# A change to a kernel

A Trainium2 kernel in raw Bass. Each change is traced through the code before it is run; then its result is given, and at the end why.

## The inputs

From the reference program:

~~~python
D_MODEL = 2048
BATCH = 1
SEQ = 256
DEPTH = 2
N_MIXERS = 2
EPS = 1e-6
CHUNK = 128
GMLP_WIDTH = D_MODEL
GMLP_GROUP = 128
GMLP_GROUPS = GMLP_WIDTH // GMLP_GROUP
HEAD_DIM = 128
HEADS_PER_GROUP = D_MODEL // 256
DILATION_CONFIGS = ((128, 1), (512, 4), (2048, 16))
N_DIL = len(DILATION_CONFIGS)
ATTN_WIDTH = HEADS_PER_GROUP * HEAD_DIM
QKV_WIDTH = 3 * N_DIL * ATTN_WIDTH
ROT_DIM = HEAD_DIM // 4
ROPE_THETA = 500000.0
FFN_DIM = 5632
CONV_WIDTH = 3
kernel_name = "hybrid_gmlp_dilated_attn_convffn"
_drawn_inputs = setup_inputs
def setup_inputs(seed: int = 0) -> dict:
    key = jax.random.key(seed)
    ks = jax.random.split(key, 24)
    n_a = (DEPTH + 1) // 2
    n_b = DEPTH // 2
    f32 = jnp.float32
    def dense(k, shape, fan_in):
        return jax.random.normal(k, shape, f32) * (fan_in ** -0.5)
    def gain(k, shape):
        return 1.0 + 0.02 * jax.random.normal(k, shape, f32)
    return {
        "x": jax.random.normal(ks[0], (BATCH, SEQ, D_MODEL), f32),
        "a_ln": gain(ks[1], (n_a, D_MODEL)),
        "a_w_in": dense(ks[2], (n_a, D_MODEL, 2 * GMLP_WIDTH), D_MODEL),
        "a_sgu_ln_g": gain(ks[3], (n_a, GMLP_WIDTH)),
        "a_sgu_ln_b": 0.02 * jax.random.normal(ks[4], (n_a, GMLP_WIDTH), f32),
        "a_w_s": dense(ks[5], (n_a, GMLP_GROUPS, CHUNK, CHUNK), CHUNK),
        "a_b_s": gain(ks[6], (n_a, GMLP_GROUPS, CHUNK)),
        "a_w_out": dense(ks[7], (n_a, GMLP_WIDTH, D_MODEL), GMLP_WIDTH),
        "b_ln": gain(ks[8], (n_b, D_MODEL)),
        "b_w_qkv": dense(ks[9], (n_b, D_MODEL, QKV_WIDTH), D_MODEL),
        "b_w_o": dense(ks[10], (n_b, ATTN_WIDTH, D_MODEL), ATTN_WIDTH),
        "ffn_ln": gain(ks[11], (DEPTH, D_MODEL)),
        "ffn_w_gate": dense(ks[12], (DEPTH, D_MODEL, FFN_DIM), D_MODEL),
        "ffn_w_up": dense(ks[13], (DEPTH, D_MODEL, FFN_DIM), D_MODEL),
        "ffn_conv_w": dense(ks[14], (DEPTH, CONV_WIDTH, FFN_DIM), CONV_WIDTH),
        "ffn_conv_b": 0.02 * jax.random.normal(ks[15], (DEPTH, FFN_DIM), f32),
        "ffn_w_down": dense(ks[16], (DEPTH, FFN_DIM, D_MODEL), FFN_DIM),
        "final_ln": gain(ks[17], (D_MODEL,)),
    }
def setup_inputs(seed=0):
    import zlib
    import numpy as np
    out = dict(_drawn_inputs(seed))
    spreads = {}
    factors = {'a_ln': 3.035,
     'a_sgu_ln_g': 7.091,
     'a_sgu_ln_b': 6.998,
     'a_b_s': 4.583,
     'b_ln': 8.0,
     'ffn_ln': 3.277,
     'ffn_conv_b': 4.669,
     'final_ln': 2.82}
    for name, (base, spread) in spreads.items():
        noise = np.random.default_rng([zlib.crc32(name.encode()), seed]).standard_normal(out[name].shape)
        drawn = base * np.exp(spread * noise) if base else spread * noise
        out[name] = __import__('jax').numpy.asarray(drawn.astype(out[name].dtype))
    for name, factor in factors.items():
        out[name] = (out[name] * factor).astype(out[name].dtype)
    return out
~~~

## The kernel

This version passes the check below. Parts that the changes do not touch are left out, as marked.

~~~python
from contextlib import ExitStack
import numpy as np
import concourse.bass as bass
from concourse import mybir
F32 = mybir.dt.float32
F32R = mybir.dt.float32r
BF16 = mybir.dt.bfloat16
ACT = mybir.ActivationFunctionType
ALU = mybir.AluOpType
AX_X = mybir.AxisListType.X
P = 128
S = 256
D = 2048
KT = D // P
FFN = 5632
FB = FFN // P
HEADS = 8
GROUPS = 3
E = 128
CHUNK = 128
EPS = 1e-6
ROT = E // 4
# ... lines 23 to 26 left out
UT = 8
# ... lines 28 to 31 left out
U_U = U_V + KT * KT // UT
# ... lines 33 to 35 left out
U_QKV = U_D0 + KT * FB // UT
V_TILES = 4
V_BLOCKS = HEADS * GROUPS // V_TILES
V_UNITS = V_TILES * KT // UT
HEAD_UNITS = 2 * GROUPS * KT // UT
U_HEADS = U_QKV + (V_BLOCKS - 1) * V_UNITS
U_VLAST = U_HEADS + HEADS * HEAD_UNITS
U_WO = U_VLAST + V_UNITS
U_F1 = U_WO + KT * HEADS // UT
# ... lines 45 to 51 left out
HEAD_PAIRS = GROUPS
P_WO = P_QKV + HEADS * HEAD_PAIRS
# ... lines 54 to 61 left out
COLS = 4 * P
BLOCKS = D // COLS
# ... lines 64 to 70 left out
SKEW = 32
LINE = 256
# ... lines 73 to 75 left out
FIRST_KT = UT // 2
# ... lines 77 to 96 left out
Q0 = S + (GROUPS - 1) * P
SC = 2 * Q0
# ... lines 99 to 102 left out
def trunk(nc, w_stream, x_t, gain_d, vecs_d, ln_row, ws_t, bs_row, mask_d, rope_d, fin_row, out):
    with ExitStack() as ctx:
        def sb(name, shape, dt=F32):
            return ctx.enter_context(nc.sbuf_tensor(name, shape, dt))
        def sem(name):
            return ctx.enter_context(nc.semaphore(name))
# ... lines 109 to 111 left out
        w_hi = [sb(f"w_hi{i}", [P, UC + LINE // 4], F32R) for i in range(RING)]
        w_lo = [sb(f"w_lo{i}", [P, UC + LINE // 4], F32R) for i in range(RING)]
# ... lines 114 to 116 left out
        arena_bytes = FB * row + LINE
        sb("moving", [P, (KT + FB) * 2 * S + (SKEW + LINE) // 4])
# ... lines 119 to 148 left out
        fin_rinv = sb("fin_rinv", [P, 2])
        def place(name, at, shape, dt=F32):
            assert at + int(np.prod(shape[1:])) * 4 <= arena_bytes
            return nc.alloc_sbuf_tensor_at(name, shape, dt, offset=arena_at + at)
        hid = place("hid", LINE - SKEW, [P, FB, 2 * S], F32R)
        BLK = S * 4
        V = place("V", 0, [P, 2, D])
        U = place("U", KT * BLK, [P, KT, S])
        GX = place("GX", 2 * KT * BLK, [P, KT, 2 * S], F32R)
        at = 4 * KT * BLK
        WS = place("WS", at, [P, KT, P])
        BS = place("BS", at + 8 * BLK, [P, KT, P])
        v_junk = place("v_junk", 2 * KT * BLK, [P, D // 2])
        ln_gain = place("ln_gain", 3 * KT * BLK, [P, D])
        ln_bias = place("ln_bias", 3 * KT * BLK + D * 4, [P, D])
        warm_r = place("warm_r", 2 * KT * BLK, [P, 2 * S], F32R)
        warm_b = place("warm_b", 2 * KT * BLK + 2 * BLK, [P, 2 * S], BF16)
        OX = place("OX", 0, [P, HEADS, 2 * S], F32R)
        at = HEADS * 2 * BLK
        QK = [place(f"QK{i}", at + i * 6 * BLK, [P, GROUPS, 2, S]) for i in range(2)]
        at += 12 * BLK
        VA = place("VA", at, [P, 2, HEADS * GROUPS * E])
        at += 2 * HEADS * GROUPS * E * 4
        swap = place("swap", at, [P, 2, S])
# ... lines 173 to 179 stand in the diff
                    for i in range(2)] + [place("down_tok2", at - 4 * SC * 4, [P, 2, COLS])]
# ... lines 181 to 186 stand in the diff
        acc = [ctx.enter_context(nc.psum_tensor(f"acc{i}", [P, 2, 2 * S], F32)) for i in range(2)]
        sc_ps = ctx.enter_context(nc.psum_tensor("sc_ps", [P, 3, 512], F32))
        sc_flat = sc_ps[:, :, :].rearrange("p b c -> p (b c)")
        misc = ctx.enter_context(nc.psum_tensor("misc", [P, 512], F32))
        v_acc = [acc[0], acc[1], sc_ps, acc[1]]
        mix_ps = [sc_ps[:, 2, 0:S], misc[:, 0:S]]
        out_ps = [sc_ps[:, 2, 0:S], misc[:, 0:S]]
        score_parts = ((0, Q0, 0), (Q0, SC, Q0))
        turned = [sc_ps[:, 0, :], sc_ps[:, 1, :], sc_ps[:, 2, :], misc[:, :]]
        raw_landed = [sem(f"raw_landed{i}") for i in range(RING)]
        raw_half = [sem(f"raw_half{i}") for i in range(HALVED)]
        hi_half = sem("hi_half")
# ... lines 199 to 207 left out
        out_written = sem("out_written")
# ... lines 209 to 243 left out
        gx_hi = sem("gx_hi")
        gx_ready = sem("gx_ready")
        tap2 = sem("tap2")
        tap1 = sem("tap1")
        tap0 = sem("tap0")
        silued = sem("silued")
        hid_made = sem("hid_made")
        hid_hi = sem("hid_hi")
        hid_ready = sem("hid_ready")
        swapped = sem("swapped")
        rope_sin = sem("rope_sin")
# ... lines 255 to 260 stand in the diff
        maxed = sem("maxed")
        exped = sem("exped")
        rsum_inv = sem("rsum_inv")
        normed = sem("normed")
        p_turned = sem("p_turned")
        pt_ready = sem("pt_ready")
        attended = sem("attended")
        o_hi = sem("o_hi")
        o_ready = sem("o_ready")
        down_copied = sem("down_copied")
        down_turned = sem("down_turned")
        h_to_turn = sem("h_to_turn")
# ... lines 273 to 282 left out
        y_out_dve = [sem(f"y_out_dve{t}") for t in range(2)]
        y_out_act = [sem(f"y_out_act{t}") for t in range(2)]
# ... lines 285 to 289 left out
            return ap.rearrange("p (a b) -> p a b", a=4)
        def vec(c):
            return vecs[:, c:c + 1]
        def placed(tiles, slot, u, a=0, b=UC):
            at = SKEW // 4 if u < U_U or U_QKV <= u < U_HEADS or U_VLAST <= u < U_WO else 0
            return tiles[slot][:, at + a:at + b]
        def by_chunk(ap):
            return ap.rearrange("p g (n t) -> p g n t", n=2)
        def mixed_of(g):
            return V[:, :, P * g:P * (g + 1)]
        def mixed_pair(j):
            return V[:, :, 2 * P * j:2 * P * (j + 1)].rearrange("p n (g t) -> p g n t", g=2)
# ... lines 302 to 307 stand in the diff
        @block.sync
        def _(sp):
            def load(u, q, slot):
                sp.dma_start(raw[slot][:, :], w_stream[u, :, :]).then_inc(raw_landed[slot], 16)
            def load_x(i):
                sp.dma_start(h[:, 2 * i:2 * i + 2, :], x_t[:, 2 * i:2 * i + 2, :]).then_inc(x_landed[i], 16)
            for u in range(RING):
                if u in X_UNITS:
                    load_x(X_UNITS.index(u))
                if u < HALVED:
                    sp.dma_start(raw[u][:, 0:UC // 2], w_stream[u, :, 0:UC // 2]).then_inc(raw_half[u], 16)
                    sp.dma_start(raw[u][:, UC // 2:UC], w_stream[u, :, UC // 2:UC]).then_inc(raw_landed[u], 16)
                else:
                    load(u, 0, u)
            for u in range(RING, OPENING):
                if u in X_UNITS:
                    load_x(X_UNITS.index(u))
                sp.wait_ge(lo_ready, u + 1 - RING)
                load(u, u // RING, u % RING)
            sp.dma_start(vecs[:, :], vecs_d).then_inc(vecs_landed, 16)
            with sp.Fori(OPENING // RING, UNITS // RING) as q:
# ... lines 329 to 347 stand in the diff
            nc.gpsimd.memset(eps[:, :], EPS).then_inc(cleared, 1)
            nc.gpsimd.memset(gu[:, :, 0:2], 0.0).then_inc(cleared, 1)
            nc.gpsimd.memset(ident[:, :], 0.0).then_inc(cleared, 1)
            pool.wait_ge(cleared, 4)
            nc.gpsimd.affine_select(out=ident[:, :], in_=ident[:, :], compare_op=ALU.not_equal, fill=1.0,
                                    base=0, pattern=[[-1, P]], channel_multiplier=1).then_inc(ident_set, 1)
            def norm_sums(n, pairs):
                pool.wait_ge(ms_ready, n)
                nc.gpsimd.memset(ssum[:, :], 0.0).then_inc(ss_clear, 1)
                pool.wait_ge(ss_clear, n + 1)
                with pool.Fori(0, pairs) as i:
                    pool.wait_ge(squared, pairs * (n - 1) + 1 + i)
# ... lines 360 to 376 left out
            for j in range(KT // 2 - 1):
                pool.wait_ge(gelued, P_U + j + 1)
                pool.wait_ge(mix_ready, 2 * j + 2)
                nc.gpsimd.tensor_tensor(by_chunk(U[:, 2 * j:2 * j + 2, :]), by_chunk(U[:, 2 * j:2 * j + 2, :]),
                                        mixed_pair(j), ALU.mult).then_inc(gated, 1)
# ... lines 382 to 391 left out
        def _(act):
            def split_step(first, s, rounds=0):
# ... lines 394 to 397 left out
                nc.scalar.activation(placed(w_hi, slot, c), raw[slot][:, :], ACT.Copy).then_inc(hi_ready, 1)
            def settled():
                act.wait_ge(vecs_landed, 16)
            def high_copy(pair, s, done):
                act.wait_ge(units_done, done)
                nc.scalar.activation(hc[:, :, :], acc[s][:, :, 0:S], ACT.Copy).then_inc(hcopied, 1)
            def square_pair(n, pr):
                nc.scalar.activation(sq[:, :, :], h[:, pair_of(pr), :], ACT.Square).then_inc(squared, 1)
            def norm_pair(n, pr):
                wait_pos(act, ss_added, NORM_PAIRS * n + pr)
                settled()
                for b in range(2):
# ... lines 410 to 412 left out
                    nc.scalar.activation(to, source, ACT.Copy,
# ... lines 414 to 419 left out
            def v_evac(c, t):
                act.wait_ge(units_done, U_V + V_DONE[c])
                act.wait_ge(tok_rinv_ready, 1)
                nc.scalar.activation(V[:, t, COLS * c:COLS * (c + 1)], v_acc[c][:, t, :], ACT.Gelu_apprx_tanh,
                                     scale=tok_rinv[:, t:t + 1], accum_out=v_rows[:, t, c:c + 1]).then_inc(v_gelued, 1)
            def v_square(n):
                t, half = n // 2, n % 2
                act.wait_ge(v_shift_ready, 1)
                wait_pos(act, v_squared, n)
                nc.scalar.activation(v_junk[:, :], V[:, t, D // 2 * half:D // 2 * (half + 1)], ACT.Square,
                                     bias=v_shift[:, t:t + 1], accum_out=v_squares[:, t, half:half + 1])\
# ... lines 431 to 442 left out
            def down_copy(c):
# ... lines 444 to 446 left out
                for t in range(2):
                    nc.scalar.activation(down_of(c)[:, t, :], acc[c % 2][:, t, :], ACT.Copy).then_inc(down_copied, 1)
            def h_turn(n):
# ... lines 450 to 452 left out
                nc.scalar.activation(h[:, 2 * n:2 * n + 2, :].rearrange("p a b -> p (a b)"), turned[n % 4], ACT.Copy)\
# ... lines 454 to 460 left out
            def y_out(t):
                act.wait_ge(y_biased, 1)
                act.wait_ge(y_squared, 2 * BLOCKS - 1 + t)
                nc.scalar.activation(fin_std[:, t:t + 1], y_rows[:, t, BLOCKS - 1:BLOCKS], ACT.Sqrt,
                                     bias=y_bias[:, t:t + 1], scale=1.0 / D).then_inc(fin_rms[t], 1)
                act.wait_ge(fin_rinv_ready[t], 1)
                for c in (1, 2):
                    at = Z[:, t, COLS * c:COLS * (c + 1)]
                    nc.scalar.activation(at, at, ACT.Copy, scale=fin_rinv[:, t:t + 1]).then_inc(y_out_act[t], 1)
            def ffn_evac(layer, pair, j, stage, s, done):
# ... lines 471 to 484 left out
                if stage == 3:
                    act.wait_ge(hid_made, f + 1)
                    settled()
                    nc.scalar.activation(hid[:, j, 0:S], hidden[:, :], ACT.Copy).then_inc(hid_hi, 1)
# ... lines 489 to 532 left out
            nc.scalar.activation(std[:, 0:1], eps[:, :], ACT.Copy).then_inc(rms_ready, 1)
            act.wait_ge(gain_landed, 16)
            def x_high(kt):
                act.wait_ge(x_landed[kt // 2], 16)
                nc.scalar.activation(X[:, kt, 0:S], h[:, kt, :], ACT.Copy, scale=gain[:, kt:kt + 1]).then_inc(x_hi, 1)
# ... lines 538 to 541 left out
            for u in range(HALVED):
                act.wait_ge(raw_half[u], 16)
                nc.scalar.activation(placed(w_hi, u, u, 0, UC // 2), raw[u][:, 0:UC // 2], ACT.Copy).then_inc(hi_half, 1)
# ... lines 545 to 547 left out
                nc.scalar.activation(placed(w_hi, u, u, UC // 2, UC), raw[u][:, UC // 2:UC], ACT.Copy).then_inc(hi_ready, 1)
# ... lines 549 to 570 left out
            for k in range(4, KT * KT // UT + 4):
# ... lines 572 to 576 left out
                if k == 8:
                    act.wait_ge(v_var_ready, 1)
                    act.wait_ge(cleared, 4)
                    nc.scalar.activation(v_std[:, :], v_var[:, :], ACT.Sqrt, bias=eps[:, :], scale=1.0 / D)\
                        .then_inc(v_std_ready, 1)
                for jg in range(NORM_PAIRS):
                    if k == gx_step(jg):
                        act.wait_ge(gated, jg + 1)
                        act.wait_ge(v_normed, 2 * BLOCKS)
                        nc.scalar.activation(GX[:, pair_of(jg), 0:S], U[:, pair_of(jg), :], ACT.Copy).then_inc(gx_hi, 1)
# ... lines 587 to 597 left out
            def va_evac(b, done):
                act.wait_ge(units_done, done)
                act.wait_ge(tok_rinv_ready, 2)
                nc.scalar.activation(VA[:, 0, COLS * b:COLS * (b + 1)], acc[b % 2][:, 0, :], ACT.Copy,
                                     scale=tok_rinv[:, 0:1]).then_inc(va_ready[0], 1)
            def evac(h_, m, stage):
                pair, par = P_QKV + HEAD_PAIRS * h_ + m, h_ % 2
                if stage == 0:
                    act.wait_ge(units_done, U_HEADS + HEAD_UNITS * h_ + 4 * (m + 1))
                    act.wait_ge(pair_summed, pair)
                    nc.scalar.activation(hc[:, :, :], acc[(pair - P_QKV + 1) % 2][:, :, 0:S], ACT.Copy).then_inc(hcopied, 1)
                if stage == 1:
                    gi = GROUPS * h_ + m
                    act.wait_ge(pair_taken, pair + 1 - ADDED_QKV)
                    act.wait_ge(swap_clear, 1)
                    wait_pos(act, roped, gi)
                    nc.scalar.activation(swap[0:HALF, :, :], QK[par][2 * HALF:3 * HALF, m, :, :], ACT.Copy)\
# ... lines 615 to 620 stand in the diff
                    nc.scalar.activation(sm[:, a:b], sm[:, a:b], ACT.Exp, bias=nmax[:, t:t + 1],
# ... lines 622 to 629 stand in the diff
                nc.scalar.activation(by_parity(OX[:, h_, 0:S]), parities(out_ps[h_ % 2]), ACT.Copy).then_inc(o_hi, 1)
            def head_step(h_, t):
                last = h_ - 1
                if last >= 0:
                    if t in (0, 1):
                        evac(last, GROUPS - 1, t)
                    if t == 0 and 0 < last < HEADS - 1:
                        head_out(last - 1)
                    if t == 4:
                        softmax_exp(last)
                    if t == (8 if h_ < HEADS else 7):
# ... lines 641 to 646 stand in the diff
                    rms(2)
                    nc.scalar.activation(tok_std[:, :], misc[:, S:S + 2], ACT.Sqrt, bias=eps[:, :]).then_inc(tok_rms, 1)
                if s == V_UNITS + 1 or s > V_UNITS and s % V_UNITS == 0:
                    va_evac(s // V_UNITS - 1, U_QKV + s // V_UNITS * V_UNITS)
            for h_ in range(HEADS):
                for t in range(HEAD_UNITS):
                    split_step(U_HEADS + HEAD_UNITS * h_, t)
                    if h_ == 0 and t == 0:
                        va_evac(V_BLOCKS - 2, U_HEADS)
                    head_step(h_, t)
            for t in range(V_UNITS):
                split_step(U_VLAST, t)
# ... lines 659 to 664 stand in the diff
            head_out(last)
            with act.Fori(0, 4) as i:
                for s in range(2, 6):
                    c = s // 2 - 1
                    split_step(U_WO, s, rounds=i)
                    if s % 2:
                        residual(3, P_WO + 2 * i + c, 2 * i + c)
            for s in range(2, 4):
                split_step(U_F1, s)
            ffn(1, U_F1, P_F1, U_D1, P_D1)
            last_down()
        @block.vector
        def _(dve):
            def split_step(first, s, rounds=0):
# ... lines 679 to 681 left out
                nc.vector.tensor_tensor(placed(w_lo, slot, c), raw[slot][:, :], placed(w_hi, slot, c), ALU.subtract)\
# ... lines 683 to 694 left out
            def x_low(n, pr):
                for b in range(2):
# ... lines 697 to 700 left out
                    nc.vector.scalar_tensor_tensor(to, source, vecs[:, one(GAINS[n] + 2 * pr + b)], high,
                                                   ALU.mult, ALU.subtract).then_inc(x_ready, 1)
            def take_pair(pair):
                dve.wait_ge(pair_summed, pair + 1)
                nc.vector.tensor_tensor(gu[:, :, 2:S + 2], tsum[:, :, :], over(rinv, 2), ALU.mult)\
# ... lines 706 to 717 left out
            def ffn_evac(layer, pair, j, stage, s):
# ... lines 719 to 722 left out
                if stage == 1:
                    dve.wait_ge(tap2, f + 1)
                    nc.vector.scalar_tensor_tensor(conv[:, :], gu[:, 0, 1:S + 1], vecs[:, one(cv + FB + j)], conv[:, :],
                                                   ALU.mult, ALU.add).then_inc(tap1, 1)
                    dve.wait_ge(tap1, f + 1)
                    nc.vector.scalar_tensor_tensor(conv[:, :], gu[:, 0, 0:S], vecs[:, one(cv + j)], conv[:, :],
                                                   ALU.mult, ALU.add).then_inc(tap0, 1)
                if stage == 2:
                    dve.wait_ge(silued, f + 1)
                    dve.wait_ge(hid_ready, f + 1)
                    nc.vector.tensor_tensor(hidden[:, :], act_g[:, :], gu[:, 1, 2:S + 2], ALU.mult)\
                        .then_inc(hid_made, 1)
                if stage == 3:
                    dve.wait_ge(hid_hi, f + 1)
                    nc.vector.tensor_tensor(hid[:, j, S:2 * S], hidden[:, :], hid[:, j, 0:S], ALU.subtract)\
# ... lines 738 to 766 left out
                    dve.wait_ge(units_done, U_D1 + LAST_UNITS * (c + 1))
                else:
                    dve.wait_ge(first_half_done, 1)
                dve.wait_ge(h_turned, NORM_PAIRS)
                nc.vector.tensor_tensor(turned_h(t, c), by_tile(acc[c % 2][:, t, :]), turned_h(t, c), ALU.add)\
                    .then_inc(y_added, 1)
            def y_gain(c, t):
                dve.wait_ge(fin_landed, 16)
                dve.wait_ge(y_added, 2 * c + t + 1)
                nc.vector.tensor_tensor(by_tile(Z[:, t, COLS * c:COLS * (c + 1)]), turned_h(t, c),
                                        by_tile(fin_gain[:, COLS * c:COLS * (c + 1)]), ALU.mult).then_inc(y_gained, 1)
            def y_out(t):
# ... lines 779 to 790 stand in the diff
                        split_step(U_D1, s)
                    if s >= LAST_UNITS:
                        c, k = s // LAST_UNITS - 1, s % LAST_UNITS
                        if k < 2:
                            y_add(c, k)
                        elif k < 4:
                            y_gain(c, k - 2)
                    if s == BLOCKS * LAST_UNITS - 3:
                        dve.wait_ge(y_squared, 2 * (BLOCKS - 1))
                        nc.vector.reduce_sum(y_part[:, :], y_rows[:, :, 0:BLOCKS - 1], AX_X).then_inc(y_parted, 1)
                        dve.wait_ge(y_parted, 1)
                        nc.vector.tensor_scalar(y_bias[:, :], y_part[:, :], 1.0 / D, EPS, ALU.mult, ALU.add)\
# ... lines 803 to 810 left out
            def first_low(kt):
                dve.wait_ge(x_hi, kt + 1)
                nc.vector.scalar_tensor_tensor(X[:, kt, S:2 * S], h[:, kt, :], gain[:, kt:kt + 1], X[:, kt, 0:S],
                                               ALU.mult, ALU.subtract).then_inc(x_ready, 1)
# ... lines 815 to 822 left out
            for u in range(HALVED):
                dve.wait_ge(hi_half, u + 1)
                nc.vector.tensor_tensor(placed(w_lo, u, u, 0, UC // 2), raw[u][:, 0:UC // 2], placed(w_hi, u, u, 0, UC // 2),
                                        ALU.subtract).then_inc(lo_half, 1)
# ... lines 827 to 829 left out
                nc.vector.tensor_tensor(placed(w_lo, u, u, UC // 2, UC), raw[u][:, UC // 2:UC],
                                        placed(w_hi, u, u, UC // 2, UC), ALU.subtract).then_inc(lo_ready, 1)
# ... lines 832 to 838 left out
            for s in range(OPENING - AHEAD, BLOCKS * BLOCK_UNITS + 4):
# ... lines 840 to 846 left out
                if s == BLOCKS * BLOCK_UNITS + 2:
# ... lines 848 to 850 left out
                    nc.vector.tensor_scalar(v_shift[:, :], v_sum[:, :], -1.0 / D, None, ALU.mult).then_inc(v_shift_ready, 1)
            def v_norm(c, t):
                at = V[:, t, COLS * c:COLS * (c + 1)]
                dve.wait_ge(ln_landed, 32)
                nc.vector.scalar_tensor_tensor(at, at, v_shift[:, t:t + 1], ln_gain[:, COLS * c:COLS * (c + 1)],
                                               ALU.add, ALU.mult).then_inc(v_gained, 1)
                dve.wait_ge(v_gained, 2 * c + t + 1)
                nc.vector.scalar_tensor_tensor(at, at, v_rinv[:, t:t + 1], ln_bias[:, COLS * c:COLS * (c + 1)],
                                               ALU.mult, ALU.add).then_inc(v_normed, 1)
# ... lines 860 to 865 left out
            def gx_low(jg):
                dve.wait_ge(gx_hi, jg + 1)
                nc.vector.tensor_tensor(GX[:, pair_of(jg), S:2 * S], U[:, pair_of(jg), :],
                                        GX[:, pair_of(jg), 0:S], ALU.subtract).then_inc(gx_ready, 1)
            for k in range(4, KT * KT // UT + 4):
# ... lines 871 to 873 left out
                if k == 33:
                    dve.wait_ge(gelued, P_U + NORM_PAIRS)
                    dve.wait_ge(mix_ready, KT)
                    nc.vector.tensor_tensor(by_chunk(U[:, KT - 2:, :]), by_chunk(U[:, KT - 2:, :]),
                                            mixed_pair(NORM_PAIRS - 1), ALU.mult).then_inc(gated, 1)
# ... lines 879 to 910 left out
            def va_evac(b, done):
                dve.wait_ge(units_done, done)
                nc.vector.tensor_scalar(VA[:, 1, COLS * b:COLS * (b + 1)], acc[b % 2][:, 1, :], tok_rinv[:, 1:2], None,
                                        ALU.mult).then_inc(va_ready[1], 1)
            def evac(h_, m, stage):
                pair, par = P_QKV + HEAD_PAIRS * h_ + m, h_ % 2
                if stage == 0:
# ... lines 918 to 921 left out
                    nc.vector.tensor_tensor(QK[par][:, m, :, :], tsum[:, :, :], over(rinv, 2), ALU.mult)\
                        .then_inc(pair_taken, 1)
                if stage == 1:
                    gi = GROUPS * h_ + m
                    rows = 3 * HALF
                    dve.wait_ge(rope_landed, 16)
                    dve.wait_ge(swapped, 2 * gi + 2)
                    nc.vector.tensor_tensor(swap[0:rows, :, :], swap[0:rows, :, :],
                                            rope[0:rows, 1, None, :].broadcast_to([rows, 2, S]), ALU.mult)\
                        .then_inc(rope_sin, 1)
                    nc.vector.tensor_tensor(QK[par][0:rows, m, :, :], QK[par][0:rows, m, :, :],
                                            rope[0:rows, 0, None, :].broadcast_to([rows, 2, S]), ALU.mult)\
                        .then_inc(rope_cos, 1)
                    dve.wait_ge(rope_sin, gi + 1)
# ... lines 936 to 941 stand in the diff
                for a, b, c in score_parts:
                    nc.vector.scalar_tensor_tensor(sm[:, a:b], sc_flat[:, c:c + b - a], float(E) ** -0.5, mask[:, a:b],
                                                   ALU.mult, ALU.add).then_inc(masked, 1)
                for t, (a, b, _) in enumerate(score_parts):
                    dve.wait_ge(masked, 2 * h_ + t + 1)
                    nc.vector.reduce_max(nmax[:, t:t + 1], sm[:, a:b], AX_X, negate=True).then_inc(maxed, 1)
            def normalize(h_):
                dve.wait_ge(exped, 2 * h_ + 2)
                nc.vector.reciprocal(rrec[:, :], rsum[:, :]).then_inc(rsum_inv, 1)
                dve.wait_ge(rsum_inv, h_ + 1)
                for t, (a, b, _) in enumerate(score_parts):
                    nc.vector.tensor_scalar(sm[:, a:b], sm[:, a:b], rrec[:, t:t + 1], None, ALU.mult)\
                        .then_inc(normed, 1)
            def head_out(h_):
                dve.wait_ge(o_hi, h_ + 1)
                nc.vector.tensor_tensor(by_parity(OX[:, h_, S:2 * S]), parities(out_ps[h_ % 2]), by_parity(OX[:, h_, 0:S]),
                                        ALU.subtract).then_inc(o_ready, 1)
            def head_step(h_, t):
                last = h_ - 1
                if last >= 0:
                    if t in (0, 1):
                        evac(last, GROUPS - 1, t)
                    if t == 0 and 0 < last < HEADS - 1:
                        head_out(last - 1)
                    if t == 3:
# ... lines 967 to 974 stand in the diff
                    inverse_rms(2)
                    dve.wait_ge(tok_rms, 2)
                    nc.vector.reciprocal(tok_rinv[:, :], tok_std[:, :]).then_inc(tok_rinv_ready, 1)
                    dve.wait_ge(tok_rinv_ready, 2)
                if s == V_UNITS + 1 or s > V_UNITS and s % V_UNITS == 0:
                    va_evac(s // V_UNITS - 1, U_QKV + s // V_UNITS * V_UNITS)
            for h_ in range(HEADS):
                for t in range(HEAD_UNITS):
                    split_step(U_HEADS + HEAD_UNITS * h_, t)
                    if h_ == 0 and t == 0:
                        va_evac(V_BLOCKS - 2, U_HEADS)
                    head_step(h_, t)
            for t in range(V_UNITS):
                split_step(U_VLAST, t)
# ... lines 989 to 994 stand in the diff
            head_out(last)
            for s in range(2, 2 * NORM_PAIRS + 2):
                pr = s // 2 - 1
                if s % 2 == 0:
                    dve.wait_ge(pair_summed, P_WO + pr)
                    residual(3, P_WO + pr, pr, pr % 2, U_WO + 2 * (pr + 1))
                split_step(U_WO, s)
                if s % 2 and pr >= LOW_LATER:
                    x_low(3, pr - LOW_LATER)
            for k in range(LOW_LATER):
                x_low(3, NORM_PAIRS - LOW_LATER + k)
# ... lines 1006 to 1010 left out
        def _(pe):
            def multiply(u, slot, tiles, needs=None):
                pe.wait_ge(lo_ready, u + 1)
                for n, (bank, moving, kt, first, last) in enumerate(tiles):
# ... lines 1015 to 1018 left out
                    nc.tensor.matmul(bank, hi, moving[:, kt, :], start=first, stop=False)
                    op = nc.tensor.matmul(bank[:, S:2 * S], lo, moving[:, kt, 0:S], start=False, stop=last)
                op.then_inc(units_done, 1)
            def tiles_of(pair_set, moving, k_tiles, n):
                at = [n * UT + t for t in range(UT)]
                return [(acc[pair_set][:, a // k_tiles, :], moving, a % k_tiles, a % k_tiles == 0,
                         a % k_tiles == k_tiles - 1) for a in at]
            def token_unit(u, slot, banks, moving, k0, k_tiles, needs=None):
                pe.wait_ge(lo_ready, u + 1)
                for j in range(2):
# ... lines 1029 to 1031 left out
                    hi, lo = placed(w_hi, slot, u, COLS * j, COLS * (j + 1)), placed(w_lo, slot, u, COLS * j, COLS * (j + 1))
                    for t in range(2):
                        bank = banks[:, t, :]
                        xh, xl = moving[:, kt, P * t:P * (t + 1)], moving[:, kt, S + P * t:S + P * (t + 1)]
                        nc.tensor.matmul(bank, xh, hi, start=(kt == 0), stop=False)
                        nc.tensor.matmul(bank, xl, hi, start=False, stop=False)
                        op = nc.tensor.matmul(bank, xh, lo, start=False, stop=(kt == k_tiles - 1))
                op.then_inc(units_done, 1)
            def first_unit(u):
                for j in range(2):
                    hi, lo = placed(w_hi, u, u, COLS * j, COLS * (j + 1)), placed(w_lo, u, u, COLS * j, COLS * (j + 1))
# ... lines 1043 to 1046 left out
                    for bank, xh, xl in halves:
                        nc.tensor.matmul(bank, xh, hi, start=(j == 0), stop=False)
                    pe.wait_ge(x_ready, j + 1)
                    for bank, xh, xl in halves:
                        nc.tensor.matmul(bank, xl, hi, start=False, stop=False)
                    pe.wait_ge((lo_half, lo_ready)[j], u + 1)
                    for bank, xh, xl in halves:
                        op = nc.tensor.matmul(bank, xh, lo, start=False, stop=False)
# ... lines 1055 to 1077 left out
            def pairs_by_depth(u, pair, moving, needs, n=None, ms_at=5):
                for k in range(FIRST):
                    p, at = k % 2, k // 2 * FIRST_KT
                    if k < 2:
                        wait_pos(pe, pair_summed, pair + p - 1)
                    multiply(u + k, k % RING, [(acc[p][:, b, :], moving, kt, kt == 0, kt == KT - 1)
                                               for kt in range(at, at + FIRST_KT) for b in range(2)],
# ... lines 1085 to 1104 left out
            def last_down():
# ... lines 1106 to 1118 left out
                for t in range(2):
                    for n in range(LAST_UNITS - ENDING, LAST_UNITS):
# ... lines 1121 to 1123 left out
                        for j in range(2):
                            kt = 2 * n + j
                            hi, lo = w_hi[slot][:, COLS * j:COLS * (j + 1)], w_lo[slot][:, COLS * j:COLS * (j + 1)]
                            bank = acc[c % 2][:, t, :]
                            xh, xl = hid[:, kt, P * t:P * (t + 1)], hid[:, kt, S + P * t:S + P * (t + 1)]
                            nc.tensor.matmul(bank, xh, hi, start=False, stop=False)
                            nc.tensor.matmul(bank, xl, hi, start=False, stop=False)
                            op = nc.tensor.matmul(bank, xh, lo, start=False, stop=(kt == FB - 1))
# ... lines 1132 to 1161 left out
            for n, (tile, cols) in enumerate(((warm_r, 512),) * 8):
                nc.tensor.matmul(acc[1][:, 1, 0:cols], tile[:, 0:P], tile[:, 0:cols], start=True, stop=True)
# ... lines 1164 to 1183 left out
                    pe.wait_ge(v_normed, 2 * (g // 4 + 1))
                    wait_pos(pe, mix_ready, g - 1)
                    pe.wait_ge(ws_masked, 1)
                    for n in range(2):
                        op = nc.tensor.matmul(mix_ps[g % 2][:, P * n:P * (n + 1)],
                                              V[:, n, P * g:P * (g + 1)], WS[:, g, :], start=True, stop=True)
                    op.then_inc(mixed, 1)
            def gx_needed(kt):
                if kt % 2 == 0:
                    pe.wait_ge(gx_ready, kt // 2 + 1)
            product(U_AO, P_AO, KT // 2, GX, KT, gx_needed, deep=True)
            product(U_F0, P_F0, FB, X, KT, normed_ready(1), 1)
# ... lines 1196 to 1206 stand in the diff
                pe.wait_ge(normed, 2 * h_ + 2)
                for a, b, c in score_parts:
                    for n in range((b - a) // P):
                        op = nc.tensor.transpose(sc_flat[:, c + P * n:c + P * (n + 1)], sm[:, a + P * n:a + P * (n + 1)],
                                                 ident[:, :])
                op.then_inc(p_turned, 1)
            def attend(h_):
                pe.wait_ge(pt_ready, 2 * h_ + 2)
                for t in range(2):
# ... lines 1216 to 1228 stand in the diff
                if h_ >= 0:
                    if t == 2:
                        scores(h_)
                    if t == 6:
                        p_turn(h_)
                    if t == 9 and h_ < HEADS - 2:
                        attend(h_)
            def v_block(b, u0, needs=None):
                for n in range(V_UNITS):
                    u = u0 + n
                    token_unit(u, u % RING, acc[b % 2], X, 2 * n, KT, needs)
                    if b == 0 and n == 0:
# ... lines 1241 to 1244 left out
                    if b == V_BLOCKS - 1:
                        of_last(HEADS - 1, n)
            for b in range(V_BLOCKS - 1):
                if b < 2:
                    pe.wait_ge(down_copied, 2 * (BLOCKS - 1 + b))
                else:
                    for t in range(2):
                        pe.wait_ge(va_ready[t], b - 1)
                v_block(b, U_QKV + V_UNITS * b, normed_ready(2) if b == 0 else None)
            for h_ in range(HEADS):
                for t in range(HEAD_UNITS):
                    m = t // 4
                    pair = HEAD_PAIRS * h_ + m
                    if t % 4 == 0:
                        if pair < 2:
                            for n in range(2):
                                pe.wait_ge(va_ready[n], V_BLOCKS - 2 + pair)
# ... lines 1262 to 1269 left out
            last = HEADS - 1
            def out_tiles(n, kts):
                return [(acc[n // 2][:, n % 2, :], OX, kt, kt == 0, kt == HEADS - 1) for kt in kts]
            def out_part(n, kts):
                for t, (bank, moving, kt, first, last_tile) in zip(kts, out_tiles(n, kts)):
                    hi, lo = w_hi[n][:, t * P:(t + 1) * P], w_lo[n][:, t * P:(t + 1) * P]
                    nc.tensor.matmul(bank, hi, moving[:, kt, :], start=first, stop=False)
                    op = nc.tensor.matmul(bank[:, S:2 * S], lo, moving[:, kt, 0:S], start=False, stop=last_tile)
                return op
            early = range(HEADS - 2)
# ... lines 1280 to 1282 left out
            attend(last - 1)
            pe.wait_ge(lo_ready, U_WO + 2)
            out_part(1, early)
            attend(last)
            pe.wait_ge(lo_ready, U_WO + 3)
            out_part(2, early)
            pe.wait_ge(o_ready, HEADS - 1)
            for n in range(3):
                out_part(n, [HEADS - 2])
            pe.wait_ge(o_ready, HEADS)
            for n in range(3):
                out_part(n, [HEADS - 1]).then_inc(units_done, 1)
            multiply(U_WO + 3, 3, out_tiles(3, range(HEADS)))
            with pe.Fori(1, KT // 4) as i:
                two_pairs(U_WO + 4 * i, P_WO + 2 * i, OX, HEADS)
# ... lines 1298 to 1302 left out
def head_order():
    first, second, rest = list(range(HALF)), list(range(HALF, ROT)), list(range(ROT, E))
# ... lines 1305 to 1310 left out
def stream(a_w_in, a_w_out, b_w_qkv, b_w_o, gate, up, down):
    w_in = blocks(a_w_in)
    ffn = [np.stack([blocks(g), blocks(u)], 1) for g, u in zip(gate, up)]
    qkv = b_w_qkv.reshape(D, 3, GROUPS, HEADS, E).transpose(3, 2, 1, 0, 4)
    qk = qkv[:, :, 0:2][..., np.array(head_order())].reshape(HEADS, 2 * GROUPS, D, E)
    v = by_tokens(qkv[:, :, 2].reshape(HEADS * GROUPS, KT, P, E))
    first = by_tokens(w_in[KT:]).reshape(BLOCKS, BLOCK_UNITS, UT, P, P)
    parts = [np.stack([first[c, n] for c, n in V_ORDER]), w_in[:KT], by_depth(blocks(a_w_out)), ffn[0], by_tokens(blocks(down[0])),
             v[:-1], qk.reshape(-1, P, E), v[-1:], blocks(b_w_o), by_depth(ffn[1].reshape(-1, KT, P, P)), by_tokens(blocks(down[1]))]
# ... lines 1320 to 1341 left out
def kernel(x, a_ln, a_w_in, a_sgu_ln_g, a_sgu_ln_b, a_w_s, a_b_s, a_w_out, b_ln, b_w_qkv, b_w_o,
# ... lines 1343 to 1363 left out
    out = nc.dram_tensor("out", (S, D), F32, kind="ExternalOutput").ap()
    trunk(nc, *args, out)
    r = run_bass_kernel_spmd(nc, [arrays], core_ids=[0])
    return np.asarray(r.results[0]["out"]).reshape(1, S, D)
~~~

## The check

Each version is built for the chip and then run in the instruction-level simulator with its race detector on. The run must end, and the outputs must be finite and agree with the reference within bounds. A version can fail by a data race, a semaphore race, a deadlock, NaN or inf, wrong values, a read of memory that it has not written, or a refusal by the build. The simulator fills memory that was never written with NaN and refuses most reads of bytes that still belong to an earlier tile.

## Change 1, to the kernel above

~~~diff
--- before.py
+++ after.py
@@ -173,7 +173,8 @@
         rope = place("rope", at + 2 * BLK, [P, 2, S])
         at += 4 * BLK
         sm = place("sm", at, [P, SC])
-        pt = [place(f"pt{i}", at + (1 + i) * SC * 4, [P, SC]) for i in range(2)]
+        pt = [place(f"pt{i}", at + (1 + i) * SC * 4, [P, 2, S]) for i in range(2)]
+        p_hi = [place(f"p_hi{i}", at + (1 + i) * SC * 4 + 2 * BLK, [P, 2, S], F32R) for i in range(2)]
         mask = place("mask", at + 3 * SC * 4, [P, SC])
         at += 4 * SC * 4
         down_tok = [nc.alloc_sbuf_tensor_at(f"down_tok{i}", [P, 2, COLS], F32, offset=x_at + (12 + 2 * i) * row)
@@ -181,6 +182,12 @@
         nmax = place("nmax", at, [P, 2])
         rsum = place("rsum", at + 32, [P, 2])
         rrec = place("rrec", at + 64, [P, 2])
+        at += LINE
+        QR = [place(f"QR{i}", at + i * 4 * BLK, [P, 2, 2 * S], F32R) for i in range(2)]
+        at += 8 * BLK
+        p_lo = [place(f"p_lo{i}", at + i * 2 * BLK, [P, 2, S], F32R) for i in range(2)]
+        at += 4 * BLK
+        VS = [place(f"VS{i}", at + i * 2 * BLK, [P, 2, 2, E], F32R) for i in range(2)]
         Z = nc.alloc_sbuf_tensor_at("Z", [P, 2, D], F32, offset=x_at)
         y_junk = nc.alloc_sbuf_tensor_at("y_junk", [P, 2, COLS], F32, offset=x_at + 2 * D * 4)
         fin_gain = nc.alloc_sbuf_tensor_at("fin_gain", [P, D], F32, offset=x_at + 3 * D * 4)
@@ -255,6 +262,11 @@
         rope_cos = sem("rope_cos")
         roped = sem("roped")
         swap_clear = sem("swap_clear")
+        qk_hi = sem("qk_hi")
+        qk_lo = sem("qk_lo")
+        p_low_ready = sem("p_low_ready")
+        v_hi = sem("v_hi")
+        v_lo = sem("v_lo")
         va_ready = [sem(f"va_ready{t}") for t in range(2)]
         scored = sem("scored")
         masked = sem("masked")
@@ -302,6 +314,8 @@
         def pair_tiles(u):
             i = X_UNITS.index(u)
             return 2 * i, 2 * i + 1
+        def first_v(h_):
+            return VA[:, :, E * GROUPS * h_:E * (GROUPS * h_ + 1)]
         def over(ap, n):
             return ap[:, None, :].broadcast_to([P, n, S])
         block = ctx.enter_context(nc.Block())
@@ -329,19 +343,15 @@
                 for slot in range(RING):
                     sp.wait_ge(lo_ready, RING * q + (slot + 1 - RING))
                     load(RING * q + slot, q, slot)
-            def store(t, c):
-                sp.dma_start(out[P * t:P * (t + 1), COLS * c:COLS * (c + 1)], Z[:, t, COLS * c:COLS * (c + 1)])\
-                    .then_inc(out_written, 16)
+            def store(t, half):
+                cols = slice(D // 2 * half, D // 2 * (half + 1))
+                sp.dma_start(out[P * t:P * (t + 1), cols], Z[:, t, cols]).then_inc(out_written, 16)
             for t in range(2):
-                sp.wait_ge(y_out_act[t], 1)
-                store(t, 1)
-                sp.wait_ge(y_out_dve[t], 1)
-                store(t, 3)
-                sp.wait_ge(y_out_act[t], 2)
-                store(t, 2)
-                sp.wait_ge(y_out_dve[t], 2)
-                store(t, 0)
-            sp.wait_ge(out_written, 8 * 16)
+                for half in range(2):
+                    sp.wait_ge(y_out_dve[t], half + 1)
+                    sp.wait_ge(y_out_act[t], half + 1)
+                    store(t, half)
+            sp.wait_ge(out_written, 4 * 16)
         @block.gpsimd
         def _(pool):
             nc.gpsimd.memset(mean_w[:, :], 1.0 / D).then_inc(cleared, 1)
@@ -615,6 +625,9 @@
                         .then_inc(swapped, 1)
                     nc.scalar.activation(swap[2 * HALF:3 * HALF, :, :], QK[par][0:HALF, m, :, :], ACT.Copy)\
                         .then_inc(swapped, 1)
+            def qk_high(h_):
+                act.wait_ge(roped, GROUPS * h_ + 1)
+                nc.scalar.activation(QR[h_ % 2][:, :, 0:S], QK[h_ % 2][:, 0, :, :], ACT.Copy).then_inc(qk_hi, 1)
             def softmax_exp(h_):
                 for t, (a, b, _) in enumerate(score_parts):
                     act.wait_ge(maxed, 2 * h_ + t + 1)
@@ -622,8 +635,12 @@
                                          accum_out=rsum[:, t:t + 1]).then_inc(exped, 1)
             def p_turn(h_):
                 act.wait_ge(p_turned, h_ + 1)
-                for a, b, c in score_parts:
-                    nc.scalar.activation(pt[h_ % 2][:, a:b], sc_flat[:, c:c + b - a], ACT.Copy).then_inc(pt_ready, 1)
+                nc.scalar.activation(p_hi[h_ % 2][:, :, :], sc_ps[:, 0:2, 0:S], ACT.Copy).then_inc(pt_ready, 1)
+                nc.scalar.activation(pt[h_ % 2][:, :, :], sc_ps[:, 0:2, S:2 * S], ACT.Copy).then_inc(pt_ready, 1)
+            def v_high(h_):
+                for n in range(2):
+                    act.wait_ge(va_ready[n], GROUPS * h_ // V_TILES + 1)
+                nc.scalar.activation(VS[h_ % 2][:, 0, :, :], first_v(h_), ACT.Copy).then_inc(v_hi, 1)
             def head_out(h_):
                 act.wait_ge(attended, h_ + 1)
                 settled()
@@ -641,6 +658,10 @@
                         p_turn(last)
                 if h_ < HEADS and t >= 4 and t % 4 < 2:
                     evac(h_, t // 4 - 1, t % 4)
+                if h_ < HEADS and t == 6:
+                    qk_high(h_)
+                if h_ < HEADS - 1 and t == 10:
+                    v_high(h_)
             for s in range(4, (V_BLOCKS - 1) * V_UNITS):
                 split_step(U_QKV, s)
                 if s == V_UNITS:
@@ -659,6 +680,7 @@
                 head_step(HEADS, t)
             last = HEADS - 1
             va_evac(V_BLOCKS - 1, U_WO)
+            v_high(last)
             split_step(U_WO, 0)
             head_out(last - 1)
             split_step(U_WO, 1)
@@ -779,12 +801,12 @@
                 dve.wait_ge(fin_rms[t], 1)
                 nc.vector.reciprocal(fin_rinv[:, t:t + 1], fin_std[:, t:t + 1]).then_inc(fin_rinv_ready[t], 1)
                 dve.wait_ge(fin_rinv_ready[t], 1)
+                nc.vector.tensor_scalar(Z[:, t, 0:COLS], Z[:, t, 0:COLS], fin_rinv[:, t:t + 1], None, ALU.mult)\
+                    .then_inc(y_out_dve[t], 1)
                 c = BLOCKS - 1
                 nc.vector.scalar_tensor_tensor(by_tile(Z[:, t, COLS * c:COLS * (c + 1)]), turned_h(t, c),
                                                fin_rinv[:, t:t + 1], by_tile(fin_gain[:, COLS * c:COLS * (c + 1)]),
                                                ALU.mult, ALU.mult).then_inc(y_out_dve[t], 1)
-                nc.vector.tensor_scalar(Z[:, t, 0:COLS], Z[:, t, 0:COLS], fin_rinv[:, t:t + 1], None, ALU.mult)\
-                    .then_inc(y_out_dve[t], 1)
             def last_down():
                 for s in range(4, BLOCKS * LAST_UNITS):
                     if U_D1 + s + AHEAD < UNITS:
@@ -936,6 +958,18 @@
                     dve.wait_ge(rope_cos, gi + 1)
                     nc.vector.tensor_tensor(QK[par][0:rows, m, :, :], QK[par][0:rows, m, :, :], swap[0:rows, :, :],
                                             ALU.add).then_inc(roped, 1)
+            def qk_low(h_):
+                dve.wait_ge(qk_hi, h_ + 1)
+                nc.vector.tensor_tensor(QR[h_ % 2][:, :, S:2 * S], QK[h_ % 2][:, 0, :, :], QR[h_ % 2][:, :, 0:S],
+                                        ALU.subtract).then_inc(qk_lo, 1)
+            def p_low(h_):
+                dve.wait_ge(pt_ready, 2 * h_ + 1)
+                nc.vector.tensor_tensor(p_lo[h_ % 2][:, :, :], sc_ps[:, 0:2, 0:S], p_hi[h_ % 2][:, :, :],
+                                        ALU.subtract).then_inc(p_low_ready, 1)
+            def v_low(h_):
+                dve.wait_ge(v_hi, h_ + 1)
+                nc.vector.tensor_tensor(VS[h_ % 2][:, 1, :, :], first_v(h_), VS[h_ % 2][:, 0, :, :],
+                                        ALU.subtract).then_inc(v_lo, 1)
             def mask_scores(h_):
                 dve.wait_ge(mask_landed, 16)
                 dve.wait_ge(scored, h_ + 1)
@@ -967,8 +1001,14 @@
                         mask_scores(last)
                     if t == 5:
                         normalize(last)
+                    if t == (8 if h_ < HEADS else 7):
+                        p_low(last)
                 if h_ < HEADS and t >= 4 and t % 4 < 2:
                     evac(h_, t // 4 - 1, t % 4)
+                if h_ < HEADS and t == 7:
+                    qk_low(h_)
+                if h_ < HEADS - 1 and t == 11:
+                    v_low(h_)
             for s in range(4, (V_BLOCKS - 1) * V_UNITS):
                 split_step(U_QKV, s)
                 if s == V_UNITS:
@@ -989,6 +1029,7 @@
                 head_step(HEADS, t)
             last = HEADS - 1
             va_evac(V_BLOCKS - 1, U_WO)
+            v_low(last)
             split_step(U_WO, 0)
             head_out(last - 1)
             split_step(U_WO, 1)
@@ -1196,11 +1237,19 @@
             first_down()
             def scores(h_):
                 pe.wait_ge(roped, GROUPS * (h_ + 1))
-                for g in range(GROUPS):
+                pe.wait_ge(qk_lo, h_ + 1)
+                kh, kl = QR[h_ % 2][:, 1, 0:S], QR[h_ % 2][:, 1, S:2 * S]
+                for t in range(2):
+                    qh, ql = QR[h_ % 2][:, 0, P * t:P * (t + 1)], QR[h_ % 2][:, 0, S + P * t:S + P * (t + 1)]
+                    bank = sc_flat[:, Q0 * t:Q0 * t + S]
+                    nc.tensor.matmul(bank, qh, kh, start=True, stop=False)
+                    nc.tensor.matmul(bank, qh, kl, start=False, stop=False)
+                    nc.tensor.matmul(bank, ql, kh, start=False, stop=True)
+                for g in range(1, GROUPS):
                     for t in range(2):
                         q = QK[h_ % 2][:, g, 0, P * t:P * (t + 1)]
-                        a, b = (0, S) if g == 0 else (P * t, P * (t + 1))
-                        c = Q0 * t + (S + P * (g - 1) if g else 0)
+                        a, b = P * t, P * (t + 1)
+                        c = Q0 * t + S + P * (g - 1)
                         op = nc.tensor.matmul(sc_flat[:, c:c + b - a], q, QK[h_ % 2][:, g, 1, a:b], start=True, stop=True)
                 op.then_inc(scored, 1)
             def p_turn(h_):
@@ -1216,13 +1265,18 @@
                     pe.wait_ge(va_ready[t], (GROUPS * h_ + GROUPS - 1) // V_TILES + 1)
                 def v(g, t):
                     return VA[:, t, E * (GROUPS * h_ + g):E * (GROUPS * h_ + g + 1)]
-                both = pt[h_ % 2][:, :].rearrange("p (t c) -> p t c", t=2)
+                pe.wait_ge(p_low_ready, h_ + 1)
+                pe.wait_ge(v_lo, h_ + 1)
                 for n in range(2):
-                    nc.tensor.matmul(out_ps[h_ % 2], v(0, n), both[:, :, P * n:P * (n + 1)], start=(n == 0), stop=False)
+                    vh, vl = VS[h_ % 2][:, 0, n, :], VS[h_ % 2][:, 1, n, :]
+                    ph, pl = p_hi[h_ % 2][:, :, P * n:P * (n + 1)], p_lo[h_ % 2][:, :, P * n:P * (n + 1)]
+                    nc.tensor.matmul(out_ps[h_ % 2], vh, ph, start=(n == 0), stop=False)
+                    nc.tensor.matmul(out_ps[h_ % 2], vh, pl, start=False, stop=False)
+                    nc.tensor.matmul(out_ps[h_ % 2], vl, ph, start=False, stop=False)
                 for t in range(2):
                     for g in range(1, GROUPS):
                         op = nc.tensor.matmul(out_ps[h_ % 2][:, P * t:P * (t + 1)], v(g, t),
-                                              both[:, t, S + P * (g - 1):S + P * g], start=False,
+                                              pt[h_ % 2][:, t, P * (g - 1):P * g], start=False,
                                               stop=(t == 1 and g == GROUPS - 1))
                 op.then_inc(attended, 1)
             def of_last(h_, t):
~~~

### Trace

**Step 1, the hunks.**
- 173: `pt` becomes [P,2,S]; `p_hi` takes the other half of each old `pt` slot.
- 181: `QR`, `p_lo` and `VS` are placed in the arena.
- 255: five semaphores are added.
- 302: `first_v` is a VA view.
- 329: `store` goes from eight quarters to four halves; the final wait is 64.
- 615–680: ACT gains `qk_high` (t=6), `v_high` (t=10 and tail) and a re-sliced `p_turn`.
- 779: the order of the two `y_out_dve` operations is swapped.
- 936–1029: DVE gains `qk_low` (t=7), `p_low` (t=8, or 7) and `v_low` (t=11 and tail).
- 1196, 1216: PE `scores` and `attend` use three F32R products for group 0.

**Step 2, space.** With `row` = 2·256·4 = 2048 (the `moving` shape agrees; its own line is left out), `arena_bytes` = 44·2048 + 256 = 90368. OX ends at 16384, QK at 28672, VA at 53248, and swap and rope at 57344. `sm` ends at 61440, `pt0` at 63488, `p_hi0` at 65536, `pt1` at 67584, `p_hi1` at 69632, and mask at 73728. `at += LINE` gives 73984. QR (2·4096) ends at 82176, `p_lo` at 86272, and VS (2·2048) at 90368. The assert is `<=`, so the last tile fits with zero bytes over.

**Step 3, old tenants of 73984–90368.** `hid` blocks 36–43 and BS lay there. Does any writer arrive before the first down product finishes reading `hid`? The first QR write waits `roped` ≥ 1, behind head units on PE. The Trainium skill says matmuls start and complete in program order, so those reads are over. Layer 1 writes `hid` only after F1 units, which PE issues behind every `attend`. `down_tok2` still covers `sm` only, since its line precedes the new `at` changes.

**Step 4, QR.** For head 0, DVE `evac(0,0,1)` at t=5 raises `roped` to 1. ACT at t=6 waits `GROUPS * h_ + 1` = 1, and DVE at t=7 waits `qk_hi` ≥ 1. PE `scores(0)` waits `roped` ≥ 3 and `qk_lo` ≥ 1. At head 3 the values are 10, 4, 12 and 4; at head 7 they are 22, 8, 24 and 8. Each is reached by an earlier step, so no cycle forms. Is QR[h%2] rewritten while `scores(h-2)` reads it? At head h, t=4, ACT has waited `maxed` of head h−1, which follows `scored`, itself later on PE than `scores(h-2)`. DVE waited on `scored` directly. QK block 0 is overwritten at head h+2, t=4, after DVE has waited `qk_hi` for h+1.

**Step 5, score arithmetic.** `bank` for t is `sc_flat[:, 512*t:512*t+256]`, in bank t. The three products open, add and close before `g >= 1` starts other columns of the same bank. A later `start=True` clears bits, not data, and group 0 no longer needs its bits. Columns for g=1,2 are 512t+256 and 512t+384, as before. Operands in each product are both F32R.

**Step 6, probabilities.** `p_turn` on PE puts key block n of part t at bank t, column 128n. `p_hi` takes columns 0:256 of both banks and `pt` takes 256:512. In `attend`, `pt[..., t, P*(g-1):P*g]` is 0:128 for g=1 and 128:256 for g=2, which is the right data. Output [P,256] faces moving [P,2,128], 256 columns in t-major order. The first product clears and covers the whole output; the other nine add.

**Step 7, VS.** `v_high(h)` waits block 3h//4 + 1: 1 for head 0, 3 for head 3, 5 for head 6, all evacuated by head 0, t=0. Head 7 needs 6, and its call stands after `va_evac(V_BLOCKS - 1, U_WO)` on both engines. DVE's `va_evac` precedes its wait on `v_hi`, so ACT is not blocked by it. Reuse of VS[h%2] needs `attend(h-2)` over: ACT passed `head_out(h-2)` at head h, t=0; for h=7 that is `head_out(5)`. Both writers are covered, DVE through `o_hi`.

**Step 8, tail on PE.** `attend(6)` waits `v_lo` ≥ 7, made at head 6, t=11; `attend(7)` waits 8, made before DVE's `split_step(U_WO, 0)`. `v_low(last)` needs only `units_done` U_WO and ACT, and PE has issued those units before `attend`. No deadlock.

**Step 9, `p_lo` and the score banks.** `p_low(h)` reads banks 0 and 1. The next PE write there is `scores(h+1)`. For h ≤ 5, `attend(h)` has waited `p_low_ready` first. For h = 6, `scores(7)` comes before `attend(6)`; it waits `roped` ≥ 24, which DVE raises at its step t=1 after `p_low(6)`. The skill gives DVE as strict FIFO, and several DVE waits on its own later results lie between. Reuse of `p_lo` and `p_hi` is held by `head_out` of two heads earlier.

**Step 10, `p_low` beside ACT.** `dve.wait_ge(pt_ready, 2 * h_ + 1)` opens after the first ACT copy. The second copy then reads `sc_ps[:, 0:2, S:2 * S]` while DVE reads `sc_ps[:, 0:2, 0:S]`: same banks, disjoint columns, nothing orders them. The skill counts ScalarE-read against VectorE-read on one bank and quadrant as a collision on the chip. So this is a real hardware hazard. Both accesses only read and no byte is shared, so a detector working on conflicting bytes has no pair to report; whether the simulator also models read against read is not settled by any printed line. This stays open.

**Step 11, operand rules.** `p_low` has one PSUM and one SBUF input; the other new subtractions read SBUF only. All the new F32R tiles are written as F32R by ACT or DVE before PE reads them.

**Step 12, output.** Half 0 holds c=0 (`y_out_dve` 1 after the swap) and c=1 (`y_out_act` 1). Half 1 holds c=3 (`y_out_dve` 2) and c=2 (`y_out_act` 2). Four stores of 16 give 64.

**Step 13, weighing.** Shapes, counts, space and reuse agree. The riskiest new access is `p_low` in banks 0 and 1: its data order against PE is closed by `pe.wait_ge(p_low_ready, h_ + 1)` and the `roped` wait, while its overlap with the ACT read remains the one possible fault, a bank conflict. The forecast is a pass, with that conflict as the leading alternative.

Verdict before the run: it passes the check (chance of passing: 66 in 100).

### Result

The version failed with a data race.

~~~text
PsumBankConflict: PSUM bank conflict (core 0): DVE READ(sc_ps) and the earlier Activation READ(sc_ps) both use PSUM bank 4, partitions 0-31, and nothing orders them: the earlier instruction is Activation instruction #749 and engine DVE is only synchronized with Activation instructions through #748.
Prior Instruction I-1555 : ACT Activation out=[dt.float32@pt0_68_set:[[512, 128], [1, 512]]] in=[dt.float32@sc_ps_set+256:[[1536, 128], [512, 2], [1, 256]], 0, 1, 0] func=ActivationFunctionType.Copy  update:S[pt_ready]++1
Current Instruction I-3882 : DVE TensorTensor wait:S[pt_ready]>=1 out=[dt.float32r@p_lo0_81_set:[[512, 128], [1, 512]]] in=[dt.float32@sc_ps_set:[[1536, 128], [512, 2], [1, 256]], dt.float32r@p_hi0_70_set:[[512, 128], [1, 512]]] op=AluOpType.subtract  update:S[p_low_ready]++1
~~~

## Trying a fix

Step 10 found this fault. ACT #749 (I-1555) is head 0's second `p_turn` copy, into `pt0`; `p_low`'s I-3882 waits only `pt_ready` >= 1, so DVE is synchronized through #748, the `p_hi0` copy. Waiting `2 * h_ + 2` covers both reads of bank 4.

~~~diff
--- before.py
+++ after.py
@@ -964,5 +964,5 @@
                                         ALU.subtract).then_inc(qk_lo, 1)
             def p_low(h_):
-                dve.wait_ge(pt_ready, 2 * h_ + 1)
+                dve.wait_ge(pt_ready, 2 * h_ + 2)
                 nc.vector.tensor_tensor(p_lo[h_ % 2][:, :, :], sc_ps[:, 0:2, 0:S], p_hi[h_ % 2][:, :, :],
                                         ALU.subtract).then_inc(p_low_ready, 1)
~~~

`pt_ready` rises twice per head, so `2 * h_ + 2` opens after both ACT copies and orders both banks. The second copy waits on nothing that DVE's `p_low` produces, so no cycle forms, and `attend` already waits for the same count. The next ACT read of these banks follows `p_turned` of the next head, behind `normed`. No space or count changes. The remaining risk is a fault the run had not reached, in `scores(7)`, the `VS` reuse or the halved stores. Chance of passing: 88 in 100.

The patched version passed the check.

The run confirms that `pt_ready` >= `2 * h_ + 2` cures the fault in the simulator; the patched version was not run on a chip. The wait adds no order beyond what the two reads of banks 0 and 1 need. It gives up the overlap of `p_low` with ACT's second copy and keeps the whole change. The pass covers `QR`, `VS` and the halved stores only together; no run tested those hunks alone.

## Why change 1 failed

The deciding rule is in the Trainium skill's page on PSUM: two engines may not access one bank and quadrant at once, reads against reads included. Disjoint columns do not help.

Before the change ACT alone read the turned probabilities out of banks 0 and 1, so DVE had no read of them to order against the two copies. The change made DVE a second reader there.

On a chip the overlap is harmful: the page reports `PSUM_COLLISION`, status 1004 and mostly wrong data for colliding readers. This kernel on a chip is not run.

The trace in hindsight. Step 10 found the exact pair and cited the rule that read against read collides. It then noted that a detector working on conflicting bytes has "no pair to report", and left open whether the simulator models read against read. Nothing printed supported a detector that goes by bytes, and the skill page counts accesses by bank and quadrant. An unordered pair on every head should have decided the verdict.

Step 13 inherited the error by ranking a pass above a hazard left open, although it named a bank conflict as the leading alternative.

Step 9 is not at fault: `scores(7)` waits `roped` ≥ 24, which DVE raises behind `p_low(6)`, with DVE waits on its own later `rope_sin` and `rope_cos` between. The patched version keeps that arrangement, and the race detector accepted it. The address counts of step 2 and the semaphore counts of steps 4 and 7 recount correctly.

To carry over. When a new read or write of PSUM waits on a count that several instructions of another engine raise, check that the count covers the last of them that touches the same bank and quadrant, or that something else orders the two, even if all only read and their columns are disjoint.
